# A change to a kernel

A Trainium2 kernel in raw Bass. Each change is traced through the code before it is run; then its result is given, and at the end why.

## The inputs

From the reference program:

~~~python
D_MODEL = 1024
BATCH = 1
SEQ = 256
DEPTH = 1
D_MIX = D_MODEL
ATTN_HEADS = 8
HEAD_DIM = 64
D_ATTN = ATTN_HEADS * HEAD_DIM
CONV_GROUPS = 8
D_CONV = D_MIX - D_ATTN
CONV_WIDTH = 3
IDX_HEADS = 8
IDX_DIM = 64
MAX_TOPK = 256
Q_BLOCK = 128
PEER_HEADS = 8
PEER_KEYS = 128
PEER_EXPERTS = PEER_KEYS * PEER_KEYS
PEER_HALF = 128
PEER_QDIM = 2 * PEER_HALF
PEER_TOPK = 16
EPS = 1e-6
SPLITS = [D_ATTN, D_ATTN, D_ATTN, D_CONV, D_CONV, D_CONV, IDX_HEADS * IDX_DIM, IDX_DIM, IDX_HEADS]
D_IN = sum(SPLITS)
DEPTH_2 = 2
N_Q_HEADS = 8
N_KV_HEADS = 2
ATTN_WIDTH = N_Q_HEADS * HEAD_DIM
KV_WIDTH = N_KV_HEADS * HEAD_DIM
WINDOW = 128
ATTN_BLOCK = 128
GMLP_GROUPS = 4
GMLP_GROUP_DIM = 128
GMLP_WIDTH = GMLP_GROUPS * GMLP_GROUP_DIM
CHUNK = 128
SPLITS_2 = (ATTN_WIDTH, KV_WIDTH, KV_WIDTH, ATTN_WIDTH,
          GMLP_WIDTH, GMLP_WIDTH, GMLP_WIDTH, D_MODEL, D_MODEL)
IN_WIDTH = sum(SPLITS_2)
ALPHA = (2 * DEPTH_2) ** 0.25
BETA = (8 * DEPTH_2) ** -0.25
LN_EPS = 1e-5
def setup_inputs(seed=0):
    out = dict(first_inputs(seed))
    for name, value in second_inputs(seed + 1).items():
        if name != "x":
            out[name + "_2"] = value
    return out
def setup_inputs(seed=0):
    import zlib
    import numpy as np
    out = dict(_drawn_inputs(seed))
    spreads = {}
    factors = {'norm2_w': 3.552,
     'q_norm_w': 8.0,
     'k_norm_w': 8.0,
     'conv_b': 8.0,
     'attn_out_norm_w': 4.049,
     'conv_out_norm_w': 4.512,
     'b_in_2': 8.0,
     'attn_sinks_2': 58.396,
     'gmlp_ln_g_2': 64.0,
     'gmlp_ln_b_2': 64.0,
     'b_spatial_2': 29.177,
     'b_out_2': 3.041}
    for name, (base, spread) in spreads.items():
        noise = np.random.default_rng([zlib.crc32(name.encode()), seed]).standard_normal(out[name].shape)
        drawn = base * np.exp(spread * noise) if base else spread * noise
        out[name] = __import__('jax').numpy.asarray(drawn.astype(out[name].dtype))
    for name, factor in factors.items():
        out[name] = (out[name] * factor).astype(out[name].dtype)
    return out
~~~

## The kernel

This version passes the check below. Parts that the changes do not touch are left out, as marked.

~~~python
from collections import namedtuple
from contextlib import ExitStack
import concourse.bass as bass
from concourse import mybir
ALU = mybir.AluOpType
ACT = mybir.ActivationFunctionType
AX = mybir.AxisListType.X
F32 = mybir.dt.float32
F32R = mybir.dt.float32r
I32 = mybir.dt.int32
U32 = mybir.dt.uint32
P = 128
T = 256
NT = T // P
D = 1024
KC = D // P
HEADS, DH = 8, 64
HC = HEADS * DH // P
TOPK = 64
IDX_SCALE = (64 ** -0.5) * (8 ** -0.5)
ATT_SCALE = DH ** -0.5
EXPERT_HEADS, KEYS, PICKS = 8, 128, 16
LAYERS = 2
ALPHA = (2 * LAYERS) ** 0.25
RMS_EPS, LN_EPS = 1e-6, 1e-5
LOW = -3.0e38
MASKED = -1.0e30
RING = 4
PRING = 4
WUNIT = KC * 256
WPIECE = KC * P
ADA_RING = 5
ADA_TILES = 6 * D // P
ROWS = 8
N1W, N2W, B_ADA, CONV_W, CONV_B, ATT_W, CNV_W, Q_W, K_W, COLS = 0, 8, 16, 64, 76, 80, 84, 88, 89, 90
BQ, BK, BUG, BZG, BZA, BGA, BGG, BOUT, LNG, LNB, LCOLS = 0, 4, 5, 9, 13, 17, 25, 33, 41, 49, 57
RV, RVG, RSP, LROWS = 0, 128, 640, 1152
def halves(name, n=512, chunks=KC, width=256):
    return [(name, at, min(width, n - at), chunks) for at in range(0, n, width)]
# ... lines 40 to 43 left out
MIX_UNITS = len(UNITS_1)
# ... lines 45 to 50 left out
def pieces(units):
    out, place = [], 0
    for n, (name, at, width, chunks) in enumerate(units):
        for j in range(width // P):
            out.append(Piece(n, j * P, chunks, place))
            place += 1
        place += name == "idx"
    return out, -(-place // PRING) * PRING
ADA_AFTER = {3: range(16, 21), 6: (21, 22), 7: (23, 24), 8: (25, 26), 9: (27, 28), 18: range(29, 45), 22: range(45, 48)}
PIECES_1, SPAN_1 = pieces(UNITS_1[:MIX_UNITS])
PIECES_2, SPAN_2 = pieces(UNITS_2)
LO_1 = "p" * 21 + "d" * 16
HI_2 = "p" * 4 + "a" * 10 + "p" * 8 + "a" * 40
LO_2 = "d" * 38 + "p" * 20 + "d" * 4
assert len(LO_1) == len(PIECES_1) and len(LO_2) == len(PIECES_2)
def starts(units):
    at = [0]
    for _, _, width, chunks in units:
        at.append(at[-1] + width * chunks)
    return at
AT_1, AT_2 = starts(UNITS_1), starts(UNITS_2)
EARLY_HEADS = (4, 6, 8)
ROUTE_STEPS = 24
LAYER_STEPS = 32
assert N2 % RING == 0
def head1(h):
    return 2 * (h % 4) + h // 4
class Chain:
    def __init__(self, eng, sem, spare=None):
        self.eng, self.sem, self.base, self.n, self.spare = eng, sem, 0, 0, spare
    def mark(self, ins):
        self.n += 1
        ins.then_inc(self.sem, 1)
    def wait(self, back=0):
        self.eng.wait_ge(self.sem, self.base + self.n - back)
        if self.spare is not None:
            self.eng.sem_inc(self.spare)
    def link(self, ins):
        self.mark(ins)
        self.wait()
    def enter(self, i, per):
        self.start = self.base + self.n
        self.base, self.n, self.per = i * per + self.start, 0, per
    def leave(self, trips):
        assert self.n == self.per, (self.n, self.per)
        self.base, self.n, self.spare = self.start + trips * self.per, 0, None
def build(nc, a, out):
    ctx = ExitStack()
    with ctx:
        def sb(name, shape, dt=F32):
            return ctx.enter_context(nc.sbuf_tensor(name, shape, dt))
        def sem(name):
            return ctx.enter_context(nc.semaphore(name))
        wring = sb("wring", [P, RING, WUNIT])
        whi = sb("whi", [P, PRING, WPIECE], F32R)
        wlo = sb("wlo", [P, PRING, WPIECE], F32R)
        xh = sb("xh", [P, KC, T], F32R)
        xl = sb("xl", [P, KC, T], F32R)
        rows = sb("rows", [P, 2 * ROWS, D])
        xT = sb("xT", [P, KC, T])
# ... lines 111 to 119 left out
        eps = sb("eps", [P, 2])
# ... lines 121 to 127 left out
        ssum = sb("ssum", [P, NT, HEADS])
        ssink = sb("ssink", [P, NT, HEADS])
# ... lines 130 to 133 left out
        mv = sb("mv", [P, NT, 2])
        flat = rows[:, :, :].rearrange("p r d -> p (r d)")
        class Area:
            def __init__(self, ap, at=0):
                self.ap, self.at = ap, at
            def take(self, n):
                self.at += n
                assert self.at <= self.ap.shape[1]
                return self.ap[:, self.at - n:self.at]
# ... lines 143 to 201 left out
        ug = r4.take(HC * T).rearrange("p (c t) -> p c t", t=T)
        zg = r4.take(HC * T).rearrange("p (c t) -> p c t", t=T)
        ytok2 = r4.take(NT * 512).rearrange("p (n f) -> p n f", n=NT)
        sgg = p2[:, 0:KC * T].rearrange("p (c t) -> p c t", t=T)
        brow = r4.take(LAYERS * LROWS)[0:1].rearrange("o (l n) -> o l n", l=LAYERS)
        ya2T = qT
# ... lines 208 to 215 left out
        def full(ap):
            return ap.bitcast(F32)
        pj = ctx.enter_context(nc.psum_tensor("pj", [P, 2, 512], F32))
        aux = ctx.enter_context(nc.psum_tensor("aux", [P, 6, 512], F32))
# ... lines 220 to 233 left out
        proj = sem("proj")
# ... lines 235 to 237 left out
        xh_ready, x_split = sem("xh_ready"), sem("x_split")
        y_hi, y_split, merged_hi, merged_split = sem("y_hi"), sem("y_split"), sem("merged_hi"), sem("merged_split")
# ... lines 240 to 245 left out
        def at(l, per, k):
            return k if l is None else l * per + k
# ... lines 248 to 250 left out
        att2 = {s: sem(f"att2_{s}") for s in names}
# ... lines 252 to 260 left out
        peer_out, peer_turned, x_ready = sem("peer_out"), sem("peer_turned"), sem("x_ready")
        bias_iota, bias_lin, bias_ready = sem("bias_iota"), sem("bias_lin"), sem("bias_ready")
        vn_ready, vn_std, vn_stat = sem("vn_ready"), sem("vn_std"), sem("vn_stat")
# ... lines 264 to 274 left out
        def seats(banks):
            out, m = [], 0
            for b, n in enumerate(banks):
                out += [(b, j, m, m + n) for j in range(n)]
                m += n
            return out
        SEATS_1, SEATS_2 = seats(BANKS_1), seats(BANKS_2)
        assert len(SEATS_1) == M1 and len(SEATS_2) == M2
        def chunk_out(m, l=None, width=T):
            b, j, _, _ = (SEATS_1 if l is None else SEATS_2)[m]
            return pj[:, b % 2, j * T:j * T + width]
        def chunk_wait(eng, m, l=None):
            if l is None:
                eng.wait_ge(proj, SEATS_1[m][3])
            else:
                eng.wait_ge(proj, l * M2 + (M1 + SEATS_2[m][3]))
        def done(units, token_major):
            n, out = 0, []
            for name, at, width, _ in units:
                for j in range(width // P):
                    if name not in token_major:
                        n += 1
                        out.append(n)
                    else:
                        n += NT if at and j == 0 else 0
                        out.append(n if at else n + 1)
                n += name == "idx"
            return out
# ... lines 303 to 306 left out
        A2, D2 = OWN_2.count("a"), OWN_2.count("d")
        def bank_free(pe, m, l=None):
            own, at_ = (OWN_1, SEATS_1) if l is None else (OWN_2, SEATS_2)
            b, j, first, _ = at_[m]
            if j == 0 and b >= 2:
                last = at_[first - 1][2]
                who = own[last - 1]
                n = own[:last].count(who)
                taken_ = {"a": taken_act, "d": taken_dve}[who]
                if l is None:
                    pe.wait_ge(taken_, n)
                else:
                    pe.wait_ge(taken_, l * {"a": A2, "d": D2}[who] + {"a": A1, "d": D1}[who] + n)
        def w_wait(eng, n, l=None):
            if l is None:
                eng.wait_ge(w_loaded[n % RING], 16 * (n // RING + 1))
            else:
                eng.wait_ge(w_loaded[(N1 + n) % RING], l * (16 * N2 // RING) + 16 * ((N1 + n) // RING + 1))
        def w_slot(n, l=None):
            _, _, width, chunks = (UNITS_1 if l is None else UNITS_2)[n]
            s = n % RING if l is None else (N1 + n) % RING
            return wring[:, s, 0:chunks * width].rearrange("p (k n) -> p k n", n=width)
        def parts(n, l=None):
            piece = (PIECES_1 if l is None else PIECES_2)[n]
            return [z[:, piece.place % PRING, 0:piece.chunks * P].rearrange("p (k n) -> p k n", n=P) for z in (whi, wlo)]
        def part_pairs(n):
            def at_(k, l):
                s = (PIECES_1 if l is None else PIECES_2)[n].place % PRING
                return [z[:, s:s + 2, k * P:(k + 1) * P] for z in (whi, wlo)]
            return at_
        def piece_of_unit(n, l=None):
            piece = (PIECES_1 if l is None else PIECES_2)[n]
            return w_slot(piece.unit, l)[:, :, piece.column:piece.column + P]
        def split_hi(eng, n, l=None):
            plan, span = (PIECES_1, 0) if l is None else (PIECES_2, SPAN_2)
            if plan[n].column == 0:
                w_wait(eng, plan[n].unit, l)
            before = [k for k, z in enumerate(plan) if z.place <= plan[n].place - PRING]
            if before:
                if l is None:
                    eng.wait_ge(proj, DONE_1[before[-1]])
                else:
                    eng.wait_ge(proj, l * M2 + (M1 + DONE_2[before[-1]]))
            elif l is not None:
                last = [k for k, z in enumerate(plan) if z.place <= plan[n].place - PRING + span][-1]
                eng.wait_ge(proj, l * M2 + (M1 + DONE_2[last] - M2))
            if l is None or HI_2[n] == "a":
                nc.scalar.copy(parts(n, l)[0], piece_of_unit(n, l)).then_inc(w_hi["a"], 1)
            else:
                eng.sem_inc(pool_spare)
                eng.tensor_copy(parts(n, l)[0], piece_of_unit(n, l)).then_inc(w_hi["p"], 1)
        def split_lo(eng, who, n, l=None):
            assert (LO_1 if l is None else LO_2)[n] == who
            if l is None:
                eng.wait_ge(w_hi["a"], n + 1)
            else:
                by = HI_2[n]
                eng.wait_ge(w_hi[by], l * HI_2.count(by) + ((len(LO_1) if by == "a" else 0) + HI_2[:n + 1].count(by)))
            hi, lo = parts(n, l)
            eng.tensor_tensor(lo, piece_of_unit(n, l), full(hi), ALU.subtract).then_inc(w_lo[who], 1)
        def split_wait(eng, n, l=None):
            if l is None:
                eng.wait_ge(w_lo[LO_1[n]], LO_1[:n + 1].count(LO_1[n]))
            else:
                who = LO_2[n]
                eng.wait_ge(w_lo[who], l * LO_2.count(who) + (LO_1.count(who) + LO_2[:n + 1].count(who)))
        def last_piece(u, plan):
            return max(n for n, z in enumerate(plan) if z.unit == u)
        def q1(h, t):
            return qn[64 * (h // 4):64 * (h // 4) + 64, h % 4, t * P:(t + 1) * P]
        def k1(h, s):
            return kn[64 * (h // 4):64 * (h // 4) + 64, h % 4, 0:s]
        def q2(h, t):
            return qT[64 * (h // 4):64 * (h // 4) + 64, h % 4, t * P:(t + 1) * P]
        def k2(h, s):
            return kT[64 * (h // 4):64 * (h // 4) + 64, 0:s]
        def probs(buf, t, h):
            s = (t + 1) * P
            return buf[t][:, h * s:(h + 1) * s]
        def probs_T(buf, t, s):
            return buf[t][:, s * HEADS * P:(s + 1) * HEADS * P].rearrange("p (h q) -> p h q", q=P)
        def logit_bank(t, h):
            return aux[:, h // 4, (h % 4) * P:(h % 4 + 1) * P] if t == 0 else \
                aux[:, 2 + h // 2, (h % 2) * T:(h % 2 + 1) * T]
        block = ctx.enter_context(nc.Block())
        @block.sync
        def _(sp):
            sp.dma_start(xT[:, :, :], a["xT"].rearrange("c p t -> p c t")).then_inc(x_loaded, 16)
            def load_ada(n):
                if n >= ADA_RING:
                    sp.wait_ge(ada_used, n - ADA_RING + 1)
                sp.dma_start(ada[:, n % ADA_RING, :], a["w_ada"][n]).then_inc(ada_loaded[n % ADA_RING], 16)
            for n in range(2 * KC):
                load_ada(n)
            for n, (name, at, width, chunks) in enumerate(UNITS_1):
                if n >= RING:
                    was = n - RING
                    if was < MIX_UNITS:
                        split_wait(sp, last_piece(was, PIECES_1))
                        if UNITS_1[was][0] == "idx":
                            sp.wait_ge(proj, DONE_1[last_piece(was, PIECES_1)] + 1)
                    elif UNITS_1[was][0] == "wq":
                        sp.wait_ge(queries, UNITS_1[was][1] // P + 2)
                    else:
                        sp.wait_ge(expert_scores, UNITS_1[was][1] // (2 * KEYS) + 2)
                sp.dma_start(wring[:, n % RING, 0:width * chunks], a["w1"][:, AT_1[n]:AT_1[n + 1]]).then_inc(w_loaded[n % RING], 16)
                for k in ADA_AFTER.get(n, ()):
                    load_ada(k)
            sp.wait_ge(queries, 2 * EXPERT_HEADS)
            sp.wait_ge(expert_scores, EXPERT_HEADS)
            with sp.Fori(0, LAYERS) as l:
                for n, (name, at, width, chunks) in enumerate(UNITS_2):
                    slot = (N1 + n) % RING
                    if n >= RING:
                        split_wait(sp, last_piece(n - RING, PIECES_2), l)
                    else:
                        k = last_piece(n - RING + N2, PIECES_2)
                        who = LO_2[k]
                        sp.wait_ge(w_lo[who], l * LO_2.count(who) + (LO_1.count(who) - LO_2[k + 1:].count(who)))
                    sp.dma_start(wring[:, slot, 0:width * chunks],
                                 a["w2"][bass.ds(l, 1), :, AT_2[n]:AT_2[n + 1]].rearrange("o p n -> (o p) n")).then_inc(w_loaded[slot], 16)
            sp.wait_ge(x_ready, KC * (1 + LAYERS))
            sp.dma_start(out.rearrange("c p t -> p c t"), xT[:, :, :]).then_inc(stored, 16)
            sp.wait_ge(stored, 16)
        @block.gpsimd
        def _(pool):
            chain = Chain(pool, pool_chain)
            spare = pool_spare
            pool.memset(eps[:, 0:1], RMS_EPS).then_inc(const_ready, 1)
            pool.memset(eps[:, 1:2], LN_EPS).then_inc(const_ready, 1)
            pool.memset(ones[:, :], 1.0).then_inc(const_ready, 1)
            pool.memset(zeros[:, 0:1], 0.0).then_inc(u_used, ROWS)
# ... lines 439 to 482 left out
                                          base=P, pattern=[[0, HEADS], [-1, T]], channel_multiplier=1))
            pool.affine_select(out=bias8[:, :, :], in_=bias8[:, :, :], compare_op=ALU.is_ge, fill=MASKED,
                               base=-1, pattern=[[0, HEADS], [1, T]], channel_multiplier=-1).then_inc(bias_ready, 1)
            with pool.Fori(0, LAYERS) as l:
                for n in range(PRING):
                    split_hi(pool, n, l)
                pool.wait_ge(x_ready, l * KC + KC)
                pool.wait_ge(taken_dve, l * D2 + D1)
                pool.sem_inc(spare)
                for c in range(KC):
                    ins = pool.tensor_scalar(xb[:, c, :], xT[:, c, :], ALPHA, None, ALU.mult)
                    ins.then_inc(xb_ready, 1)
                for n in range(14, 22):
                    split_hi(pool, n, l)
                for n in range(38, 58):
                    split_lo(pool, "p", n, l)
        @block.scalar
        def _(act):
            chain = Chain(act, act_chain)
            act.dma_start(cbc, a["c"].partition_broadcast(P).rearrange("p o d -> p (o d)")).then_inc(c_loaded, 16)
            act.dma_start(cols[:, :], a["cols"]).then_inc(cols_loaded, 16)
            act.wait_ge(c_loaded, 16)
            nc.scalar.activation(cbc, cbc, ACT.Silu).then_inc(c_silu, 1)
            act.wait_ge(x_loaded, 16)
            for c in range(KC):
                nc.scalar.activation(sq[:, c, :], xT[:, c, :], ACT.Square).then_inc(squares, 1)
            act.wait_ge(const_ready, 2)
            act.wait_ge(sums, 1)
            nc.scalar.activation(rstd[:, :], aux[:, 0, 0:T], ACT.Sqrt, bias=eps[:, 0:1], scale=1.0 / D).then_inc(std_ready, 1)
            rounded = [0]
            def round_to(n, l=None):
                for k in range(rounded[0], n):
                    if l is None or HI_2[k] == "a":
                        split_hi(act, k, l)
                rounded[0] = n
            round_to(2)
            for c in range(KC):
                act.wait_ge(h_scaled, c + 1)
                nc.scalar.activation(xh[:, c, :], hT[:, c, :], ACT.Identity, bias=mod[:, c:c + 1])
                nc.scalar.activation(hT[:, c, :], hT[:, c, :], ACT.Identity, bias=mod[:, c:c + 1]).then_inc(h_ready, 1)
            round_to(PRING)
            act.dma_start(wsT[:, :, :], a["wsT"].rearrange("g s t -> s g t")).then_inc(par_loaded, 16)
# ... lines 525 to 528 left out
            def take(dst, func=ACT.Copy, l=None, width=T, sq_to=None, **kw):
                m = taken[0]
                taken[0] += 1
                chunk_wait(act, m, l)
                if sq_to is not None:
                    nc.scalar.activation(sq_to, chunk_out(m, l, width), ACT.Square).then_inc(qk_sq, 1)
                nc.scalar.activation(dst, chunk_out(m, l, width), func, **kw).then_inc(taken_act, 1)
# ... lines 536 to 554 left out
            def qk_root(n):
                for b in range(2):
                    act.wait_ge(qk_sum, 2 * n + b + 1)
                    nc.scalar.activation(sq[:, 4 * n + 2 * b:4 * n + 2 * b + 2, :].rearrange("p c t -> p (c t)"),
                                         aux[:, 2 * n + b, :], ACT.Sqrt, bias=eps[:, 0:1], scale=1.0 / DH).then_inc(qk_std, 1)
            qk_root(0)
            for t in range(NT):
# ... lines 562 to 568 left out
            def exps(s, buf, t, l=None):
                act.wait_ge(s["negmax"], at(l, NT, t + 1))
                for h in range(HEADS):
                    nc.scalar.activation(probs(buf, t, h), probs(buf, t, h), ACT.Exp, bias=smax[:, t, h:h + 1],
                                         accum_out=ssum[:, t, h:h + 1]).then_inc(s["probs"], 1)
            def p_out(s, buf, t, l=None):
                for k in range(t + 1):
                    for hh in range(2):
                        b = 2 * t + 2 * k + hh
                        act.wait_ge(s["p_turned"], at(l, 6, b + 1))
                        nc.scalar.copy(probs_T(buf, t, k)[:, 4 * hh:4 * hh + 4, :].rearrange("p h q -> p (h q)"), aux[:, b, :]) \
                            .then_inc(s["p_out"], 1)
# ... lines 581 to 599 left out
            act.wait_ge(conv_sum, 1)
            nc.scalar.activation(rstd[:, :], aux[:, 4, 0:T], ACT.Sqrt, bias=eps[:, 0:1], scale=1.0 / 512).then_inc(conv_std, 1)
            for t in range(NT):
                ts = slice(t * P, (t + 1) * P)
# ... lines 604 to 607 left out
                act.wait_ge(att1["y_done"], (t + 1) * HC)
                nc.scalar.copy(xh[:, 0:HC, ts], yaT[:, :, ts]).then_inc(mix_hi, 1)
            for c in range(HC):
                act.wait_ge(conv_done, c + 1)
                nc.scalar.copy(xh[:, HC + c, :], cc[:, c, :]).then_inc(mix_hi, 1)
            for c in range(KC):
                act.wait_ge(taken_dve, c + 1)
                nc.scalar.activation(sq[:, c, :], xT[:, c, :], ACT.Square).then_inc(squares, 1)
                if c in (1, 3):
                    round_to(c + 34)
            act.wait_ge(sums, 2)
            nc.scalar.activation(rstd[:, :], aux[:, 5, 0:T], ACT.Sqrt, bias=eps[:, 0:1], scale=1.0 / D).then_inc(std_ready, 1)
            for c in range(KC):
                act.wait_ge(h_scaled, KC + c + 1)
                nc.scalar.activation(hT[:, c, :], hT[:, c, :], ACT.Identity, bias=mod[:, 3 * KC + c:3 * KC + c + 1]).then_inc(h_ready, 1)
            def next_head(g):
                nc.scalar.copy(s_cur[:, :, :].rearrange("p s k -> p (s k)"),
                               s_all[:, bass.ds(g, 1), :].rearrange("p o k -> p (o k)")).then_inc(s_taken, 1)
            def scored(lo, hi):
                for h in range(lo, hi):
                    for s in range(2):
                        act.wait_ge(queries, 2 * h + s + 1)
                        if h >= 2:
                            act.wait_ge(expert_scores, h - 1)
                        nc.scalar.copy(pq[:, h % 2, s, :], aux[:, 4 + s, 0:T]).then_inc(queries_out, 1)
                    act.wait_ge(expert_scores, h + 1)
                    nc.scalar.copy(s_all[:, h::EXPERT_HEADS, :], aux[:, h % 2, :].rearrange("p (n k) -> p n k", n=NT)).then_inc(scores_out, 1)
            def gates(t, par, i, last=False):
                g = t * EXPERT_HEADS + par
                act.wait_ge(routed, 2 * i + (g + 1))
                nc.scalar.activation(gate, top, ACT.Exp, bias=negtop, accum_out=gate_sum).then_inc(gate_exp, 1)
                if not last:
                    next_head(2 * i + (g + 1))
                act.wait_ge(u_used, i * (2 * PICKS) + ((g + 1) * PICKS + ROWS))
                nc.scalar.activation(act_dots, dots, ACT.Gelu_apprx_tanh).then_inc(dots_act, 1)
            def sums_out(t):
                act.wait_ge(v_used, (t + 1) * EXPERT_HEADS * PICKS + ROWS)
                if t:
                    act.wait_ge(peer_turned, 2 * t)
                for b in range(2):
                    nc.scalar.copy(peer_tok[:, b * 512:(b + 1) * 512], aux[:, 2 + 2 * t + b, :]).then_inc(peer_out, 1)
            scored(0, 1)
            act.wait_ge(scores_out, 1)
# ... lines 651 to 661 left out
            sums_out(0)
            with act.Fori(0, EXPERT_HEADS // 2 - 1) as i:
                for par in range(2):
                    gates(1, par, i)
            for par in range(2):
                gates(1, par, EXPERT_HEADS // 2 - 1, last=par == 1)
            act.wait_ge(s_taken, NT * EXPERT_HEADS)
            act.dma_start(lnv.rearrange("p l k f -> p (l k f)"),
                          a["lnv"].partition_broadcast(P).rearrange("p o d -> p (o d)")).then_inc(late_loaded, 16)
            sums_out(1)
            act.wait_ge(u_used, NT * EXPERT_HEADS * PICKS + ROWS)
            act.dma_start(brow.rearrange("o l n -> o (l n)"), a["brow"]).then_inc(late_loaded, 16)
            with act.Fori(0, LAYERS) as l:
                taken[0] = 0
                def col(n):
                    return lcol[:, bass.ds(l, 1), n:n + 1].rearrange("p o n -> p (o n)")
                rounded[0] = PRING
                for c in range(KC):
                    act.wait_ge(x_ready, l * KC + (c + 1))
                    nc.scalar.copy(xh[:, c, :], xT[:, c, :]).then_inc(xh_ready, 1)
                for c in range(4):
                    take(qT[:, c, :], ACT.Identity, l, bias=col(BQ + c))
                    if c % 2:
                        round_to(c + 5, l)
                take(kT, ACT.Identity, l, bias=col(BK))
                round_to(9, l)
                take(v2[:, :, :].rearrange("p n f -> p (n f)"), ACT.Copy, l)
                round_to(10, l)
                for t in range(NT):
                    take(vg[:, t, :], ACT.Gelu, l, width=512)
                    round_to(12 + 2 * t, l)
                for c in range(4):
                    take(ug[:, c, :], ACT.Gelu, l, bias=col(BUG + c))
                    if c % 2:
                        round_to(c + 15, l)
                for t in range(NT):
                    exps(att2, p2_buf, t, l)
                for t in range(NT):
                    act.wait_ge(att2["sink_in"], l * NT + (t + 1))
                    nc.scalar.activation(ssink[:, t, :], ssink[:, t, :], ACT.Exp).then_inc(att2["sink_exp"], 1)
                for t in range(NT):
                    act.wait_ge(vn_stat, l * NT + (t + 1))
                    nc.scalar.activation(mv[:, t, 1:2], mv[:, t, 1:2], ACT.Sqrt, bias=eps[:, 1:2]).then_inc(vn_std, 1)
                for c in range(4):
                    take(zg[:, c, :], ACT.Silu, l, bias=col(BZG + c))
                    if c % 2:
                        round_to(c + 19, l)
                for t in range(NT):
                    p_out(att2, pt2_buf, t, l)
                for c in range(4):
                    take(za[:, c, :], ACT.Silu, l, bias=col(BZA + c))
                    if c % 2:
                        round_to(c + 23, l)
                for c in range(KC):
                    take(sga[:, c, :], ACT.Sigmoid, l, bias=col(BGA + c))
                    if c % 2:
                        round_to(c + 27, l)
                for c in range(KC):
                    take(sgg[:, c, :], ACT.Sigmoid, l, bias=col(BGG + c))
                    if c % 2:
                        round_to(c + 35, l)
                act.wait_ge(att2["y_done"], l * NT + NT)
                act.wait_ge(yg_ready, l * NT + NT)
                for c in range(2 * HC):
                    nc.scalar.copy(xh[:, c, :], (ya2T if c < HC else ug)[:, c % HC, :]).then_inc(y_hi, 1)
                for n in range(44, 52, 2):
                    round_to(n, l)
                for c in range(KC):
                    if c % 2 == 0:
                        round_to(52 + c, l)
                    if c < HC:
                        act.wait_ge(gated, l * KC + (c + 1))
                        nc.scalar.copy(xh[:, c, :], sga[:, c, :]).then_inc(merged_hi, 1)
                for c in range(HC, KC):
                    act.wait_ge(gated, l * KC + (c + 1))
                    nc.scalar.copy(xh[:, c, :], sga[:, c, :]).then_inc(merged_hi, 1)
                nc.scalar.activation(warm[:, :], eps[:, 0:1], ACT.Sqrt)
                round_to(60, l)
                round_to(62, l)
                for c in range(KC):
                    act.wait_ge(centred, l * KC + (c + 1))
                    nc.scalar.activation(sq2[:, c, :], res[:, c, :], ACT.Square).then_inc(centred_sq, 1)
                act.wait_ge(variances, l + 1)
                nc.scalar.activation(rstd[:, :], aux[:, 1, 0:T], ACT.Sqrt, bias=eps[:, 1:2]).then_inc(ln_std, 1)
                for c in range(KC):
                    act.wait_ge(ln_scaled, l * KC + (c + 1))
                    nc.scalar.activation(xT[:, c, :], res[:, c, :], ACT.Identity, bias=col(LNB + c)).then_inc(x_ready, 1)
        @block.tensor
        def _(pe):
            mm = nc.tensor.matmul
            chunk = [0]
            tile = [0]
            def next_unit(l=None):
                n = tile[0]
                tile[0] += 1
                w_wait(pe, n, l)
                return w_slot(n, l)
            def next_unit():
                n = tile[0]
                tile[0] += 1
                w_wait(pe, n)
                return w_slot(n)
            piece = [0]
            def next_pieces(n, l=None):
                first = piece[0]
                piece[0] += n
                for k in range(first, first + n):
                    split_wait(pe, k, l)
                return first
            def by_parts(o, w, x, start=True, stop=True):
                mm(o, w[0], x[0], start=start, stop=False)
                mm(o, w[0], x[1], start=False, stop=False)
                return mm(o, w[1], x[0], start=False, stop=stop)
            def input_parts(ready, count, at=0):
                seen = set()
                def chunk_parts(k):
                    if k not in seen:
                        pe.wait_ge(ready, count(k))
                        seen.add(k)
                    return xh[:, at + k, :], xl[:, at + k, :]
                return chunk_parts
            def whole(x, n, l=None):
                for _ in range(n):
                    hi, lo = parts(next_pieces(1, l), l)
                    chunks = hi.shape[1]
                    m = chunk[0]
                    chunk[0] += 1
                    bank_free(pe, m, l)
                    for k in range(chunks):
                        ins = by_parts(chunk_out(m, l), (hi[:, k, :], lo[:, k, :]), x(k), k == 0, k == chunks - 1)
                    ins.then_inc(proj, 1)
            def token_major(x, bias=None, l=None):
                m = chunk[0]
                chunk[0] += NT
# ... lines 796 to 835 left out
            def qk_sums(n):
                pe.wait_ge(qk_sq, 4 * n + 4)
                pe.wait_ge(idx_relu, 2 + 2 * n)
                for b in range(2):
                    mm(aux[:, 2 * n + b, :], blk[:, :], sq[:, 4 * n + 2 * b:4 * n + 2 * b + 2, :].rearrange("p c t -> p (c t)"),
                       start=True, stop=True).then_inc(qk_sum, 1)
# ... lines 842 to 845 left out
            def logits(s, q, k, l=None):
                for t in range(NT):
                    for h in range(HEADS):
                        ins = mm(logit_bank(t, h), q(h, t), k(h, (t + 1) * P), start=True, stop=True)
                        if h % (4 >> t) == (4 >> t) - 1:
                            ins.then_inc(s["logits"], 1)
            def turn_p(s, buf, l=None):
                for t in range(NT):
                    pe.wait_ge(s["probs"], at(l, NT * HEADS, (t + 1) * HEADS))
                    for k in range(t + 1):
                        for h in range(HEADS):
                            b = 2 * t + 2 * k + h // 4
                            ins = nc.tensor.transpose(aux[:, b, (h % 4) * P:(h % 4 + 1) * P], probs(buf, t, h)[:, k * P:(k + 1) * P], ident[:, :])
                            if h % 4 == 3:
                                ins.then_inc(s["p_turned"], 1)
            def sum_v(s, buf, v, l=None):
                for t in range(NT):
                    pe.wait_ge(s["p_out"], at(l, 6, 2 if t == 0 else 6))
                    for h in range(HEADS):
                        for k in range(t + 1):
                            ins = mm(aux[:, t, h * DH:(h + 1) * DH], probs_T(buf, t, k)[:, h, :], v(h, k), start=(k == 0), stop=(k == t))
                    ins.then_inc(s["summed"], 1)
            def turn_y(s, y, l=None):
                for t in range(NT):
                    pe.wait_ge(s["y_ready"], at(l, NT, t + 1))
                    for c in range(HC):
                        ins = nc.tensor.transpose(aux[:, 2 + t, c * P:(c + 1) * P], y[:, t, c * P:(c + 1) * P], ident[:, :])
                    ins.then_inc(s["y_turned"], 1)
# ... lines 874 to 892 left out
            def turn_h2(t):
                for c in range(KC):
                    ins = nc.tensor.transpose(h2_tok[t][:, c * P:(c + 1) * P], hT[:, c, t * P:(t + 1) * P], ident[:, :])
                ins.then_inc(h2_turned, 1)
# ... lines 897 to 916 left out
            def zero_sums(t):
                for b in range(2):
                    mm(aux[:, 2 + 2 * t + b, :], zeros[:, :], hT[:, 0:2, :].rearrange("p c t -> p (c t)"),
                       start=True, stop=False, skip_group_check=True)
            def sum_rows(t, par, i):
                g = t * EXPERT_HEADS + par
                pe.wait_ge(diag_ready, 2 * i + (g + 1))
                for j in range(PICKS):
                    pe.wait_ge(v_loaded[j % ROWS], i * 64 + 16 * (2 * g + j // ROWS + 1))
                    for b in range(2):
                        ins = mm(aux[:, 2 + 2 * t + b, :], diag[:, j, :], rows[:, ROWS + j % ROWS, b * 512:(b + 1) * 512],
                                 start=False, stop=False, skip_group_check=True)
                    ins.then_inc(v_used, 1)
            def turn_sums(t):
                for b in range(2):
                    pe.wait_ge(peer_out, 2 * t + b + 1)
                    for c in range(4):
                        ins = nc.tensor.transpose(h2_tok[t][:, (4 * b + c) * P:(4 * b + c + 1) * P],
                                                  peer_tok[:, (4 * b + c) * P:(4 * b + c + 1) * P], ident[:, :])
                    ins.then_inc(peer_turned, 1)
# ... lines 937 to 959 left out
                def bias_row(n, width):
                    return brow[:, bass.ds(l, 1), n:n + width].rearrange("o l n -> o (l n)")
# ... lines 962 to 1008 left out
        def _(dve):
# ... lines 1010 to 1012 left out
            def ada_dots(lo, hi):
                for n in range(lo, hi):
                    dve.wait_ge(ada_loaded[n % ADA_RING], 16 * (n // ADA_RING + 1))
                    tile = ada[:, n % ADA_RING, :]
                    v.tensor_tensor_reduce(tile, tile, cbc, 1.0, 0.0, ALU.mult, ALU.add, mod[:, n:n + 1]).then_inc(ada_used, 1)
            def ada_bias(lo, hi):
                dve.wait_ge(ada_used, hi)
                chain.link(v.tensor_tensor(mod[:, lo:hi], mod[:, lo:hi], cols[:, B_ADA + lo:B_ADA + hi], ALU.add))
            def ada_tiles(lo, hi):
                ada_dots(lo, hi)
                ada_bias(lo, hi)
            def part(n):
                return mod[:, n * KC:(n + 1) * KC]
            def norm(n, weight, scale):
                chain.link(v.tensor_scalar(gain[:, :], part(scale), 1.0, None, ALU.add))
                chain.link(v.tensor_tensor(gain[:, :], gain[:, :], cols[:, weight:weight + KC], ALU.mult))
                dve.wait_ge(std_ready, n + 1)
                chain.link(v.reciprocal(rstd[:, :], rstd[:, :]))
                for c in range(KC):
                    v.scalar_tensor_tensor(hT[:, c, :], xT[:, c, :], gain[:, c:c + 1], rstd[:, :], ALU.mult, ALU.mult).then_inc(h_scaled, 1)
# ... lines 1033 to 1075 left out
            def mask_logits(s, buf, bias, t, l=None):
                for h in range(HEADS):
                    dve.wait_ge(s["logits"], at(l, 6, 2 * t + h // (4 >> t) + 1))
                    if l is not None:
                        dve.sem_inc(spare)
                    chain.mark(v.tensor_tensor_reduce(probs(buf, t, h), logit_bank(t, h), bias(t, h), ATT_SCALE, LOW,
                                                      ALU.add, ALU.max, smax[:, t, h:h + 1]))
                chain.wait()
            lowered = [LO_1.count("p")]
            def low_to(n, l=None):
                for k in range(lowered[0], n):
                    split_lo(dve, "d", k, l)
                lowered[0] = n
# ... lines 1089 to 1095 left out
            def over_sums(s, y, t, l=None):
                chain.link(v.reciprocal(ssum[:, t, :], ssum[:, t, :]))
                dve.wait_ge(s["summed"], at(l, NT, t + 1))
                return v.tensor_tensor(y[:, t, :].rearrange("p (h d) -> p h d", d=DH),
                                       aux[:, t, :].rearrange("p (h d) -> p h d", d=DH),
                                       ssum[:, t, :].unsqueeze(2).broadcast_to([P, HEADS, DH]), ALU.mult)
# ... lines 1102 to 1126 left out
                v.tensor_scalar(ytok[:, t, :], ytok[:, t, :], ystat[:, t, 1:2], None, ALU.mult).then_inc(att1["y_ready"], 1)
# ... lines 1128 to 1141 left out
            for c in range(KC):
                if c in (2, 4):
                    low_to(33 + c)
                m = M1 - KC + c
                chunk_wait(dve, m)
                v.scalar_tensor_tensor(xT[:, c, :], chunk_out(m), mod[:, 2 * KC + c:2 * KC + c + 1], xT[:, c, :], ALU.mult, ALU.add) \
                    .then_inc(taken_dve, 1)
# ... lines 1149 to 1153 left out
            def flat2(ap):
                return ap.rearrange("p s k -> p (s k)")
# ... lines 1156 to 1169 left out
            def route(par, i, g):
# ... lines 1171 to 1184 left out
                chain.link(v.tensor_reduce(flat2(picked), rows_, AX, ALU.add))
                v.scalar_tensor_tensor(expert[par], picked[:, 0, :], float(KEYS), picked[:, 1, :], ALU.mult, ALU.add).then_inc(routed, 1)
            for t in range(NT):
                dve.wait_ge(h2_turned, t + 1)
                with dve.Fori(0, EXPERT_HEADS // 2) as i:
                    chain.enter(i, 2 * ROUTE_STEPS)
                    chain.spare = spare
                    for par in range(2):
                        g = t * EXPERT_HEADS + par
                        route(par, i, g)
                        for j in range(PICKS):
                            dve.wait_ge(u_loaded[j % ROWS], i * 64 + 16 * (2 * g + j // ROWS + 1))
                            row = rows[:, j % ROWS, :]
                            v.tensor_tensor_reduce(row, row, h2_tok[t], 1.0, 0.0, ALU.mult, ALU.add, dots[:, j:j + 1]).then_inc(u_used, 1)
                        dve.wait_ge(gate_exp, 2 * i + (g + 1))
                        chain.link(v.reciprocal(gate_inv, gate_sum))
# ... lines 1201 to 1206 left out
            def join(t, b):
                dve.wait_ge(peer_turned, 2 * t + b + 1)
                for c in range(4 * b, 4 * b + 4):
                    x = xT[:, c, t * P:(t + 1) * P]
                    ins = v.scalar_tensor_tensor(x, h2_tok[t][:, c * P:(c + 1) * P], mod[:, 5 * KC + c:5 * KC + c + 1], x, ALU.mult, ALU.add)
                    if t:
                        ins.then_inc(x_ready, 1)
            for b in range(2):
                join(0, b)
# ... lines 1216 to 1219 left out
                join(1, b)
            with dve.Fori(0, LAYERS) as l:
                chain.enter(l, LAYER_STEPS)
                chain.spare = spare
                def taken(n):
                    dve.wait_ge(taken_act, l * A2 + (A1 + n))
                def col(n):
                    return lcol[:, bass.ds(l, 1), n:n + 1].rearrange("p o n -> p (o n)")
                lowered[0] = 0
                def merged_low(c):
                    dve.wait_ge(merged_hi, l * KC + (c + 1))
                    v.tensor_tensor(xl[:, c, :], sga[:, c, :], full(xh[:, c, :]), ALU.subtract).then_inc(merged_split, 1)
                low_to(2, l)
                for c in range(KC):
                    dve.wait_ge(xh_ready, l * KC + (c + 1))
                    v.tensor_tensor(xl[:, c, :], xT[:, c, :], full(xh[:, c, :]), ALU.subtract).then_inc(x_split, 1)
                low_to(12, l)
                for t in range(NT):
                    taken(6 + t + 1)
                    chain.link(v.bn_stats(bn[:, t, :], vg[:, t, :]))
                    v.bn_aggr(mv[:, t, :], bn[:, t, :]).then_inc(vn_stat, 1)
                low_to(14, l)
                dve.wait_ge(bias_ready, 1)
                for t in range(NT):
                    mask_logits(att2, p2_buf, lambda t, h: bias8[:, h, (NT - 1 - t) * P:], t, l)
                    sk = sink[:, bass.ds(l, 1), :].rearrange("p o h -> p (o h)")
                    chain.link(v.tensor_tensor(smax[:, t, :], smax[:, t, :], sk, ALU.max))
                    v.tensor_scalar(smax[:, t, :], smax[:, t, :], -1.0, None, ALU.mult).then_inc(att2["negmax"], 1)
                    dve.wait_ge(att2["negmax"], l * NT + (t + 1))
                    v.tensor_tensor(ssink[:, t, :], smax[:, t, :], sk, ALU.add).then_inc(att2["sink_in"], 1)
                    low_to(16 + 2 * t, l)
                for t in range(NT):
                    dve.wait_ge(vn_std, l * NT + (t + 1))
                    chain.link(v.reciprocal(mv[:, t, 1:2], mv[:, t, 1:2]))
                    chain.link(v.tensor_scalar(vg[:, t, :], vg[:, t, :], mv[:, t, 0:1], mv[:, t, 1:2], ALU.subtract, ALU.mult))
                    chain.link(v.tensor_tensor(vg[:, t, :], vg[:, t, :], lnv[:, bass.ds(l, 1), 0, :].rearrange("p o f -> p (o f)"), ALU.mult))
                    v.tensor_tensor(vg[:, t, :], vg[:, t, :], lnv[:, bass.ds(l, 1), 1, :].rearrange("p o f -> p (o f)"), ALU.add) \
                        .then_inc(vn_ready, 1)
                low_to(26, l)
                for t in range(NT):
                    dve.wait_ge(att2["sink_exp"], l * NT + (t + 1))
                    chain.link(v.tensor_tensor(ssum[:, t, :], ssum[:, t, :], ssink[:, t, :], ALU.add))
                    over_sums(att2, ytok2, t, l).then_inc(att2["y_ready"], 1)
                low_to(28, l)
                taken(8 + 8)
                chain.link(v.tensor_tensor(ug.rearrange("p c t -> p (c t)"), ug.rearrange("p c t -> p (c t)"), zg.rearrange("p c t -> p (c t)"), ALU.mult))
                low_to(32, l)
                taken(8 + 12)
                for t in range(NT):
                    ts = slice(t * P, (t + 1) * P)
                    dve.wait_ge(att2["y_turned"], l * NT + (t + 1))
                    v.tensor_tensor(ya2T[:, :, ts], aux[:, 2 + t, :].rearrange("p (c q) -> p c q", q=P), za[:, :, ts], ALU.mult) \
                        .then_inc(att2["y_done"], 1)
                for t in range(NT):
                    ts = slice(t * P, (t + 1) * P)
                    dve.wait_ge(mixed, l * NT + (t + 1))
# ... lines 1276 to 1278 left out
                for c in range(2 * HC):
                    dve.wait_ge(y_hi, l * 2 * HC + (c + 1))
                    v.tensor_tensor(xl[:, c, :], (ya2T if c < HC else ug)[:, c % HC, :], full(xh[:, c, :]), ALU.subtract).then_inc(y_split, 1)
                taken(A2)
                for c in range(2 * KC):
                    m = A2 + c
                    chunk_wait(dve, m, l)
                    gate_ = (sga if c < KC else sgg)[:, c % KC, :]
                    v.tensor_tensor(gate_, chunk_out(m, l), gate_, ALU.mult).then_inc(taken_dve, 1)
                    if c >= KC:
                        dve.wait_ge(taken_dve, l * D2 + (D1 + c + 1))
                        v.tensor_tensor(sga[:, c % KC, :], sga[:, c % KC, :], gate_, ALU.add).then_inc(gated, 1)
                    if KC + 2 <= c < KC + 2 + HC:
                        merged_low(c - KC - 2)
# ... lines 1293 to 1295 left out
                for c in range(KC):
# ... lines 1297 to 1299 left out
                    dve.wait_ge(xb_ready, l * KC + (c + 1))
                    chunk_wait(dve, m, l)
                    v.scalar_tensor_tensor(res[:, c, :], chunk_out(m, l), col(BOUT + c), xb[:, c, :], ALU.add, ALU.add).then_inc(taken_dve, 1)
                dve.wait_ge(means, l + 1)
                for c in range(KC):
# ... lines 1305 to 1307 left out
                for c in range(KC):
                    v.scalar_tensor_tensor(res[:, c, :], res[:, c, :], col(LNG + c), rstd[:, :], ALU.mult, ALU.mult).then_inc(ln_scaled, 1)
            chain.leave(LAYERS)
def kernel(**inputs):
# ... lines 1312 to 1314 left out
    x = {k: np.ascontiguousarray(z) for k, z in inputs.items()}
    def units(plan, w):
        out = []
        for name, at, width, chunks in plan:
            z = w[name][:, at:at + width]
            out.append(z.reshape(chunks, P, width).transpose(1, 0, 2).reshape(P, chunks * width))
        return np.concatenate(out, 1)
    def col(z):
        return z.reshape(-1, P).T
    w_in = x["w_in"]
# ... lines 1325 to 1330 left out
    def cut(z, n, width):
        return z[..., at2[n]:at2[n] + width]
# ... lines 1333 to 1358 left out
    for name, z in arrays.items():
        arrays[name] = z = np.ascontiguousarray(z)
        aps[name] = nc.dram_tensor("in_" + name, z.shape, mybir.dt.from_np(z.dtype), kind="ExternalInput").ap()
    out = nc.dram_tensor("out_T", (KC, P, T), F32, kind="ExternalOutput").ap()
# ... lines 1363 to 1366 left out
~~~

## The check

Each version is built for the chip and then run in the instruction-level simulator with its race detector on. The run must end, and the outputs must be finite and agree with the reference within bounds. A version can fail by a data race, a semaphore race, a deadlock, NaN or inf, wrong values, a read of memory that it has not written, or a refusal by the build. The simulator fills memory that was never written with NaN and refuses most reads of bytes that still belong to an earlier tile.

## Change 1, to the kernel above

~~~diff
--- before.py
+++ after.py
@@ -60,7 +60,7 @@
 PIECES_1, SPAN_1 = pieces(UNITS_1[:MIX_UNITS])
 PIECES_2, SPAN_2 = pieces(UNITS_2)
 LO_1 = "p" * 21 + "d" * 16
-HI_2 = "p" * 4 + "a" * 10 + "p" * 8 + "a" * 40
+HI_2 = "p" * 4 + "a" * 10 + "pa" * 4 + "a" * 40
 LO_2 = "d" * 38 + "p" * 20 + "d" * 4
 assert len(LO_1) == len(PIECES_1) and len(LO_2) == len(PIECES_2)
 def starts(units):
@@ -339,7 +339,7 @@
             return w_slot(piece.unit, l)[:, :, piece.column:piece.column + P]
         def split_hi(eng, n, l=None):
             plan, span = (PIECES_1, 0) if l is None else (PIECES_2, SPAN_2)
-            if plan[n].column == 0:
+            if plan[n].column == 0 or (l is not None and HI_2[n - 1] != HI_2[n]):
                 w_wait(eng, plan[n].unit, l)
             before = [k for k, z in enumerate(plan) if z.place <= plan[n].place - PRING]
             if before:
@@ -492,7 +492,7 @@
                 for c in range(KC):
                     ins = pool.tensor_scalar(xb[:, c, :], xT[:, c, :], ALPHA, None, ALU.mult)
                     ins.then_inc(xb_ready, 1)
-                for n in range(14, 22):
+                for n in range(14, 22, 2):
                     split_hi(pool, n, l)
                 for n in range(38, 58):
                     split_lo(pool, "p", n, l)
@@ -671,14 +671,16 @@
             sums_out(1)
             act.wait_ge(u_used, NT * EXPERT_HEADS * PICKS + ROWS)
             act.dma_start(brow.rearrange("o l n -> o (l n)"), a["brow"]).then_inc(late_loaded, 16)
+            def input_hi(l):
+                for c in range(KC):
+                    act.wait_ge(x_ready, l * KC + (c + 1))
+                    nc.scalar.copy(xh[:, c, :], xT[:, c, :]).then_inc(xh_ready, 1)
+            input_hi(0)
             with act.Fori(0, LAYERS) as l:
                 taken[0] = 0
                 def col(n):
                     return lcol[:, bass.ds(l, 1), n:n + 1].rearrange("p o n -> p (o n)")
                 rounded[0] = PRING
-                for c in range(KC):
-                    act.wait_ge(x_ready, l * KC + (c + 1))
-                    nc.scalar.copy(xh[:, c, :], xT[:, c, :]).then_inc(xh_ready, 1)
                 for c in range(4):
                     take(qT[:, c, :], ACT.Identity, l, bias=col(BQ + c))
                     if c % 2:
@@ -699,9 +701,6 @@
                 for t in range(NT):
                     act.wait_ge(att2["sink_in"], l * NT + (t + 1))
                     nc.scalar.activation(ssink[:, t, :], ssink[:, t, :], ACT.Exp).then_inc(att2["sink_exp"], 1)
-                for t in range(NT):
-                    act.wait_ge(vn_stat, l * NT + (t + 1))
-                    nc.scalar.activation(mv[:, t, 1:2], mv[:, t, 1:2], ACT.Sqrt, bias=eps[:, 1:2]).then_inc(vn_std, 1)
                 for c in range(4):
                     take(zg[:, c, :], ACT.Silu, l, bias=col(BZG + c))
                     if c % 2:
@@ -712,19 +711,28 @@
                     take(za[:, c, :], ACT.Silu, l, bias=col(BZA + c))
                     if c % 2:
                         round_to(c + 23, l)
+                for t in range(NT):
+                    act.wait_ge(vn_stat, l * NT + (t + 1))
+                    nc.scalar.activation(mv[:, t, 1:2], mv[:, t, 1:2], ACT.Sqrt, bias=eps[:, 1:2]).then_inc(vn_std, 1)
                 for c in range(KC):
                     take(sga[:, c, :], ACT.Sigmoid, l, bias=col(BGA + c))
                     if c % 2:
                         round_to(c + 27, l)
-                for c in range(KC):
+                for c in range(KC - 2):
                     take(sgg[:, c, :], ACT.Sigmoid, l, bias=col(BGG + c))
                     if c % 2:
                         round_to(c + 35, l)
                 act.wait_ge(att2["y_done"], l * NT + NT)
+                chunk_wait(act, A2 - 1, l)
+                for c in range(HC):
+                    nc.scalar.copy(xh[:, c, :], ya2T[:, c, :]).then_inc(y_hi, 1)
+                for c in range(KC - 2, KC):
+                    take(sgg[:, c, :], ACT.Sigmoid, l, bias=col(BGG + c))
+                round_to(44, l)
                 act.wait_ge(yg_ready, l * NT + NT)
-                for c in range(2 * HC):
-                    nc.scalar.copy(xh[:, c, :], (ya2T if c < HC else ug)[:, c % HC, :]).then_inc(y_hi, 1)
-                for n in range(44, 52, 2):
+                for c in range(HC):
+                    nc.scalar.copy(xh[:, HC + c, :], ug[:, c, :]).then_inc(y_hi, 1)
+                for n in range(46, 52, 2):
                     round_to(n, l)
                 for c in range(KC):
                     if c % 2 == 0:
@@ -746,6 +754,7 @@
                 for c in range(KC):
                     act.wait_ge(ln_scaled, l * KC + (c + 1))
                     nc.scalar.activation(xT[:, c, :], res[:, c, :], ACT.Identity, bias=col(LNB + c)).then_inc(x_ready, 1)
+                input_hi(l + 1)
         @block.tensor
         def _(pe):
             mm = nc.tensor.matmul
@@ -1229,7 +1238,7 @@
                 def merged_low(c):
                     dve.wait_ge(merged_hi, l * KC + (c + 1))
                     v.tensor_tensor(xl[:, c, :], sga[:, c, :], full(xh[:, c, :]), ALU.subtract).then_inc(merged_split, 1)
-                low_to(2, l)
+                low_to(1, l)
                 for c in range(KC):
                     dve.wait_ge(xh_ready, l * KC + (c + 1))
                     v.tensor_tensor(xl[:, c, :], xT[:, c, :], full(xh[:, c, :]), ALU.subtract).then_inc(x_split, 1)
@@ -1248,6 +1257,12 @@
                     dve.wait_ge(att2["negmax"], l * NT + (t + 1))
                     v.tensor_tensor(ssink[:, t, :], smax[:, t, :], sk, ALU.add).then_inc(att2["sink_in"], 1)
                     low_to(16 + 2 * t, l)
+                low_to(26, l)
+                for t in range(NT):
+                    dve.wait_ge(att2["sink_exp"], l * NT + (t + 1))
+                    chain.link(v.tensor_tensor(ssum[:, t, :], ssum[:, t, :], ssink[:, t, :], ALU.add))
+                    over_sums(att2, ytok2, t, l).then_inc(att2["y_ready"], 1)
+                low_to(28, l)
                 for t in range(NT):
                     dve.wait_ge(vn_std, l * NT + (t + 1))
                     chain.link(v.reciprocal(mv[:, t, 1:2], mv[:, t, 1:2]))
@@ -1255,12 +1270,6 @@
                     chain.link(v.tensor_tensor(vg[:, t, :], vg[:, t, :], lnv[:, bass.ds(l, 1), 0, :].rearrange("p o f -> p (o f)"), ALU.mult))
                     v.tensor_tensor(vg[:, t, :], vg[:, t, :], lnv[:, bass.ds(l, 1), 1, :].rearrange("p o f -> p (o f)"), ALU.add) \
                         .then_inc(vn_ready, 1)
-                low_to(26, l)
-                for t in range(NT):
-                    dve.wait_ge(att2["sink_exp"], l * NT + (t + 1))
-                    chain.link(v.tensor_tensor(ssum[:, t, :], ssum[:, t, :], ssink[:, t, :], ALU.add))
-                    over_sums(att2, ytok2, t, l).then_inc(att2["y_ready"], 1)
-                low_to(28, l)
                 taken(8 + 8)
                 chain.link(v.tensor_tensor(ug.rearrange("p c t -> p (c t)"), ug.rearrange("p c t -> p (c t)"), zg.rearrange("p c t -> p (c t)"), ALU.mult))
                 low_to(32, l)
~~~

### Trace

1. Hunks in order.
 - `HI_2`: pieces 15, 17, 19, 21 go from "p" to "a"; length stays 4+10+8+40 = 62. Touches `w_hi`, `whi`.
 - `split_hi`: extra `w_wait` where the owner changes.
 - Pool: `range(14, 22, 2)`.
 - Act: the `xh` copy of `xT` becomes `input_hi(0)` before the loop and `input_hi(l + 1)` at its end; `xh`, `x_ready`, `xh_ready`.
 - Act: the `mv` square roots (`vn_std`) move from before zg to after za.
 - Act: six sgg takes, then `chunk_wait(act, A2 - 1, l)`, four `y_hi` copies, two takes, `round_to(44, l)`, wait `yg_ready`, four `y_hi` copies; later rounding starts at 46.
 - DVE: `low_to(1, l)` replaces 2; `low_to(26)`, the `ytok2` block and `low_to(28)` now precede the `vg` normalisation.

2. Ownership of pieces. Pool rounds 14, 16, 18, 20; act's `HI_2[k] == "a"` picks 15, 17, 19, 21. Each piece is rounded once. `split_lo` waits `l * HI_2.count(by) + ...HI_2[:n + 1].count(by)`, and both owners issue in rising order, so the counts recompute correctly: "p" totals 8 a trip, "a" 54. For piece 15 the count is 37 + 11 on `w_hi["a"]` in trip 0: pieces 4 to 13 plus 15. Agreed.

3. Does act read `wring` for piece 15 before its unit is loaded? Piece 15 is the second half of a unit that pool opened. `HI_2[14] != HI_2[15]` forces the wait, likewise at 17, 19, 21. At 22, act itself waited for piece 21's unit, and a new unit has column 0. At 0, `HI_2[-1]` is "a", which only repeats a column-0 wait. Could the slot be refilled before the added wait? The reload requires `split_wait(sp, last_piece(...))`, hence the unit's last lo, hence act's hi of that piece. Closed.

4. Slot waits of the pieces moved. From the takes, q is chunks 0-3, k 4, v 5, vg 6-7 (pieces 6-9), ug 8-11, zg 12-15, za 16-19, sga 20-27, sgg 28-35; from piece 10, piece n feeds chunk n-2. Act rounds 15 after taking chunk 9 and waits DONE of piece 11, chunk 9: met. Piece 17 needs chunk 11, after taking 11. Piece 19 needs chunk 13, after taking 13. Piece 21 needs chunk 15, after taking 15. DVE's `low_to(16)` and `low_to(18)` need hi 15 and 17, both issued before `exps`, so no cycle arises with `negmax`. Closed.

5. `input_hi`. Trip 0 uses waits 1 to 8, met by DVE's `join(1, b)`. At the end of trip 0 it waits 9 to 16, and at the end of trip 1 17 to 24; act's own LNB activations raise `x_ready` to exactly 16 and 24, so nothing hangs. The wait on act's own semaphore also orders read after write of `xT`. `xh_ready` ends at 24 while DVE waits for at most 16; the surplus meets no other wait.

6. Is `xh` still read when overwritten? Act arrives after `ln_scaled`, which follows the variances, `res`, and DVE's waits for the last projection chunks. All matmul reads of merged `xh`/`xl` and DVE's `merged_low` reads precede it. The last trip's extra write has no reader. The output DMA only reads `xT`, as does act. `(l + 1) * KC` is an expression of the loop index times a constant; the kernel already uses `l + 1` and `l * KC + k`, though the product of a sum is a new form with a small build risk.

7. `low_to(1)`: the next call is `low_to(12, l)` and `lowered[0]` is 1, so piece 1 follows the eight `xl` writes. Chunk 0 needs piece 0 and `xl`; piece 1's hi is pool's. Pool does not need chunk 0 for pieces 1 to 3. Closed.

8. Early `y_hi`. Act overwrites `xh[:, 0:4]`, which input projections read through chunk 35. `chunk_wait(act, A2 - 1, l)` waits the seat end of m = 35 before the copies; that is the wait the old take of m = 35 made. PE can reach it: chunk 34's bank needs the takes of the bank two earlier, done among 28-33, and pieces 36, 37 were rounded at c = 3 (`round_to(38)`). `y_done` covers `ya2T`. The two later takes read banks PE cannot refill until `taken_act` moves. No PSUM collision.

9. Can `round_to(44, l)` hang? It rounds 40-43; 43 waits for piece 39, chunk 37. Chunks 36 and 37 need pieces 38, 39 (rounded by `round_to(40)` at c = 5, lowered by pool), their bank free (chunks 32, 33 taken), and `ya` in parts. DVE makes `xl` 0-3 after `y_hi` 1-4, then stops at `y_hi` 5, which act gives only after `round_to(44)`. PE must therefore wait for at most four `y_split` before chunk 36. `input_parts(ready, count, at)` waits per k through `count(k)`; the call that sets `count` is left out. A per-chunk count closes it. DVE reaches the split after `mixed`; the old act waited `yg_ready` before any `y_hi`, so PE's mixing already preceded chunk 36.

10. The move of the normalisation. Act now signals `vn_std` after za (chunks 16-19) and `round_to(26)`. DVE before `vn_std`: `low_to(26)` needs hi 25, act after chunk 19; `sink_exp`, earlier on act; `summed`, fed by `p_out` before za; `low_to(28)` needs hi 26, 27, rounded after sga c = 1, chunk 21. Chunks 16-21 need lo 18-23, given by `low_to(26)`. Act's `vn_std` precedes sga. So vn becomes ready only after chunk 21 is taken. The remaining chain: `low_to(32)` needs hi 31, which waits chunk 25, whose lo 27 is done. No cycle on act and DVE.

11. PE's place for the mix lies in the left-out PE lines. A mix before chunk 21 would wait on `vn_ready` and deadlock. The printed lines place it only before chunk 36.

12. Data of the swapped DVE blocks. `ssum`, `ssink`, `ytok2` and aux 0-1 are disjoint from `mv`, `vg` and `lnv` by name. Chain links move whole, so the count still equals `LAYER_STEPS`. `mv` square root is ordered by `vn_stat` before and `vn_std` after. Sink exponentials precede the moved roots; `eps[:, 1:2]` is long written.

13. Weighing. No printed line yields a race or a wrong count. The riskiest new access is act's overwrite of `xh[:, 0:4]` before the last two sgg takes, closed by `chunk_wait(act, A2 - 1, l)`. The residual danger is a deadlock through PE's unseen place for the mix or its `y_split` count. The forecast is that the version passes.

Verdict before the run: it passes the check (chance of passing: 77 in 100).

### Result

The version passed the check.

## Why change 1 passed

A near version failed with a data race:

~~~text
RaceCondition: Single-core race (core 0)
READ(wring) without proper synchronization with prior op WRITE(wring) that updates w_loaded3 to 160, but this READ only waited on w_loaded3 >= 144. The prior op is SDMA packets on HWDGE queue of SP (qSPDynamicHW) engines 0,1,2,3,4,5,6,7,8,9,10,11,12,13,14,15 (#88 on engine 0).
Prior Instruction I-285 :  SP DMACopy out=[dt.float32@wring_set+6144:[[8192, 128], [1, 2048]], R64[SP_bcreg0_lo:SP_bcreg0_hi]] in=[dt.float32@in_w2_set:R[SP_tmp_283][[55296, 128], [1, 2048]], R64[SP_bcreg0_lo:SP_bcreg0_hi]] queue=qSPDynamicHW mode=Copy oob_is_err=True cce_op=AluOpType.bypass single_packet=False ant_dge_precooked=True  update:S[w_loaded3]+=16
[cut]
~~~

From that version to this one:

~~~diff
--- before.py
+++ after.py
@@ -340,5 +340,5 @@
         def split_hi(eng, n, l=None):
             plan, span = (PIECES_1, 0) if l is None else (PIECES_2, SPAN_2)
-            if plan[n].column == 0:
+            if plan[n].column == 0 or (l is not None and HI_2[n - 1] != HI_2[n]):
                 w_wait(eng, plan[n].unit, l)
             before = [k for k, z in enumerate(plan) if z.place <= plan[n].place - PRING]
~~~

The change gives act the second half of four units (pieces 15, 17, 19, 21), while pool opens each unit with pieces 14, 16, 18, 20. The old test `if plan[n].column == 0:` made only the opener wait for the load, so act would read `wring` with no wait of its own for that unit. The added `HI_2[n - 1] != HI_2[n]` gives act that wait.

The near version lacks exactly this condition. Its message names the load into `wring_set+6144`, which is slot 3 (3 x 2048), raising `w_loaded3` to 160, and a read that had waited only for 144. That is one load of 16 short, the count act would hold from its own unit four earlier in that slot. The reader is not named; it is likely act's `nc.scalar.copy` of an odd piece.

In the version before the change, pool rounded both halves in order, so its column-0 wait covered the second. Refill stays safe: `split_wait(sp, last_piece(...))` follows the lo of the last piece, which waits for act's hi.

The deciding rule comes from the message and the code: a read of a loaded slot needs the full completion count. The skill's DMA page agrees that only the full count means the data has landed. The simulator pass says nothing about the chip.

The trace in hindsight. The forecast was right. Step 3 decided it: it asked whether act reads the slot before its load and closed that with the new wait. Step 13 called the `xh[:, 0:4]` overwrite the riskiest access, yet the near run broke at step 3's place. Steps 9 and 11 rested on left-out PE lines, for the `y_split` count and the place of the mix. Step 8's "PE can reach it" checked the rounding of pieces 36 and 37 but not DVE's lowering of them, whose lines are left out. The pass settles all three doubts, and the build risk of `(l + 1) * KC` in step 6.

To carry over. When half of a loaded unit moves to another engine, check that the new reader itself waits for that unit's load, or for something issued after such a wait, since a wait placed at the unit's first column covers only the engine that executes it.
